# A change to a kernel

A Trainium2 kernel in raw Bass. Each change is traced through the code before it is run; then its result is given, and at the end why.

## The inputs

From the reference program:

~~~python
D_MODEL = 1024
BATCH = 1
SEQ = 512
DEPTH = 2
CHUNK = 64
EPS = 1e-6
NEG_INF = -1e30
ATTN_HEADS = 8
ATTN_KV_HEADS = 2
ATTN_GROUP = ATTN_HEADS // ATTN_KV_HEADS
ATTN_HEAD_DIM = 64
ATTN_WIDTH = ATTN_HEADS * ATTN_HEAD_DIM
ATTN_KV_WIDTH = ATTN_KV_HEADS * ATTN_HEAD_DIM
WINDOW = 128
WINDOW_CHUNKS = WINDOW // CHUNK
BAND = WINDOW_CHUNKS * CHUNK
NUM_BUCKETS = 32
MAX_DISTANCE = 128
POOL_WIDTH = D_MODEL // 2
POOL_WINDOWS = (2, 4, 8, 16)
POOL_GROUPS = len(POOL_WINDOWS)
POOL_GROUP_DIM = POOL_WIDTH // POOL_GROUPS
SSM_WIDTH = D_MODEL
SSM_HEAD_DIM = 64
SSM_HEADS = SSM_WIDTH // SSM_HEAD_DIM
SSM_GROUPS = 4
SSM_HEADS_PER_GROUP = SSM_HEADS // SSM_GROUPS
SSM_STATE = 128
SSM_CONV = 4
SSM_CHUNK = CHUNK
SSM_CONV_DIM = SSM_WIDTH + 2 * SSM_GROUPS * SSM_STATE
N_BRANCHES = 3
IN_WIDTH = sum(IN_SPLITS)
kernel_name = "hybrid_gated_streaming_block"
_drawn_inputs = setup_inputs
def setup_inputs(seed: int = 0) -> dict:
    key = jax.random.key(seed)
    ks = jax.random.split(key, 24)
    f32 = jnp.float32
    def nrm(k, shape, sc):
        return jax.random.normal(k, shape, f32) * sc
    dt0 = jnp.exp(jax.random.uniform(ks[12], (DEPTH, SSM_HEADS), f32, float(np.log(1e-3)), float(np.log(1e-1))))
    return {
        'x': nrm(ks[0], (BATCH, SEQ, D_MODEL), 1.0),
        'c': nrm(ks[1], (BATCH, D_MODEL), 1.0),
        'w_ada': nrm(ks[2], (DEPTH, D_MODEL, 3 * D_MODEL), 0.5 * D_MODEL ** -0.5),
        'b_ada': nrm(ks[3], (DEPTH, 3 * D_MODEL), 0.02),
        'norm_w': 1.0 + nrm(ks[4], (DEPTH, D_MODEL), 0.02),
        'w_in': nrm(ks[5], (DEPTH, D_MODEL, IN_WIDTH), D_MODEL ** -0.5),
        'rel_bias': nrm(ks[6], (NUM_BUCKETS, ATTN_HEADS), 0.5),
        'attn_sinks': nrm(ks[7], (DEPTH, ATTN_HEADS), 1.0),
        'pool_w': nrm(ks[8], (DEPTH, POOL_GROUPS, POOL_GROUP_DIM, POOL_GROUP_DIM), POOL_GROUP_DIM ** -0.5),
        'pool_scale': 1.0 + nrm(ks[9], (DEPTH, POOL_WIDTH), 0.1),
        'conv_w': nrm(ks[10], (DEPTH, SSM_CONV, SSM_CONV_DIM), SSM_CONV ** -0.5),
        'conv_b': nrm(ks[11], (DEPTH, SSM_CONV_DIM), 0.02),
        'dt_bias': dt0 + jnp.log(-jnp.expm1(-dt0)),
        'a_log': jnp.log(jax.random.uniform(ks[13], (DEPTH, SSM_HEADS), f32, 1.0, 16.0)),
        'd_skip': 1.0 + nrm(ks[14], (DEPTH, SSM_HEADS), 0.1),
        'ssm_norm_w': 1.0 + nrm(ks[15], (DEPTH, SSM_WIDTH), 0.02),
        'w_pa': nrm(ks[16], (DEPTH, ATTN_WIDTH, D_MODEL), ATTN_WIDTH ** -0.5),
        'w_pb': nrm(ks[17], (DEPTH, POOL_WIDTH, D_MODEL), POOL_WIDTH ** -0.5),
        'w_pc': nrm(ks[18], (DEPTH, SSM_WIDTH, D_MODEL), SSM_WIDTH ** -0.5),
        'w_out': nrm(ks[19], (DEPTH, D_MODEL, D_MODEL), D_MODEL ** -0.5),
        'final_norm_w': 1.0 + nrm(ks[20], (D_MODEL,), 0.02),
    }
def setup_inputs(seed=0):
    import zlib
    import numpy as np
    out = dict(_drawn_inputs(seed))
    spreads = {}
    factors = {'norm_w': 6.944,
     'rel_bias': 4.758,
     'attn_sinks': 8.0,
     'pool_scale': 4.02,
     'conv_b': 64.0,
     'd_skip': 200.0,
     'ssm_norm_w': 192.149,
     'final_norm_w': 27.304,
     'a_log': 2.864}
    for name, (base, spread) in spreads.items():
        noise = np.random.default_rng([zlib.crc32(name.encode()), seed]).standard_normal(out[name].shape)
        drawn = base * np.exp(spread * noise) if base else spread * noise
        out[name] = __import__('jax').numpy.asarray(drawn.astype(out[name].dtype))
    for name, factor in factors.items():
        out[name] = (out[name] * factor).astype(out[name].dtype)
    return out
~~~

## The kernel

This version passes the check below. Parts that the changes do not touch are left out, as marked.

~~~python
from contextlib import ExitStack
import numpy as np
import concourse.bass as bass
from concourse import mybir
F32 = mybir.dt.float32
F32R = mybir.dt.float32r
ALU = mybir.AluOpType
ACT = mybir.ActivationFunctionType
AX_X = mybir.AxisListType.X
ds = bass.ds
P = 128
SEQ, D, DEPTH = 512, 1024, 2
CHUNK = 64
PAIR = 2 * CHUNK
PAIRS = SEQ // PAIR
KT = D // P
EPS = 1e-6
HEADS, KV, HD = 8, 2, 64
# ... lines 19 to 23 left out
BT_ = PW // P
SH, SG, SP_, SN = 16, 4, 64, 128
HPG = SH // SG
CONV = 4
CONV_DIM = D + 2 * SG * SN
CT = CONV_DIM // P
# ... lines 30 to 32 left out
COL_GL = COL_DT + SH
U_QKV, U_GA, U_Z, U_XBC, U_MIX, U_B, U_C, U_OUT, COUPLES = 0, 3, 5, 9, 17, 29, 37, 45, 49
MIX = 3
V_BADA, V_NORM, V_PSC, V_CB, V_CW, V_SNW = 0, 24, 32, 36, 52, 116
# ... lines 37 to 43 stand in the diff
    rel = np.arange(-(2 * CHUNK - 1), CHUNK)
    half = BUCKETS // 2
    n = np.abs(rel)
    exact = half // 2
# ... lines 48 to 61 left out
def build(nc, x, c, w_ada, b_ada, norm_w, w_in, rel_bias, attn_sinks, pool_w, pool_scale, conv_w, conv_b, dt_bias,
# ... lines 63 to 71 left out
    out_t = out.rearrange("b (t p) n -> (b p) t n", p=P)
    with ExitStack() as ctx:
        def sb(name, shape, dt=F32):
            return ctx.enter_context(nc.sbuf_tensor(name, shape, dt))
        def sem(name):
            return ctx.enter_context(nc.semaphore(name))
        def sem2(name):
            return [sem(f"{name}{b}") for b in range(2)]
        xT = sb("xT", [P, KT, SEQ])
        h_hi = sb("h_hi", [P, KT, SEQ], F32R)
        h_lo = sb("h_lo", [P, KT, SEQ], F32R)
# ... lines 83 to 85 left out
        w_hi = sb("w_hi", [P, 2, KT, P], F32R)
        w_lo = sb("w_lo", [P, 2, KT, P], F32R)
# ... lines 88 to 96 left out
        cols = sb("cols", [P, DEPTH, V_ROWS])
        gmul = sb("gmul", [P, KT])
        fcol = sb("fcol", [P, 2 * KT])
# ... lines 100 to 106 left out
        sm = sb("sm", [P, 5, HEADS])
# ... lines 108 to 117 left out
        step_rows = nc.dram_tensor("step_rows", [PAIRS, SH, PAIR], F32).ap()
        exp_rows = nc.dram_tensor("exp_rows", [PAIRS, SH, PAIR], F32).ap()
# ... lines 120 to 128 left out
        sum_sq = buf_b
        g_log, g_inv, g_tmp = buf_r[:, 0:512], buf_x[:, 0:512], buf_x[:, 512:1024]
        main = [ctx.enter_context(nc.psum_tensor(f"main{b}", [P, SEQ], F32)) for b in range(2)]
# ... lines 132 to 137 stand in the diff
        s_hi = sem2("w_hi_done")
        s_tile, s_evac = sem2("tile_product"), sem2("tile_evacuated")
        s_first, s_head = sem("first_rows_of_out_tile"), sem("first_rows_of_first_couple")
# ... lines 141 to 147 left out
        s_xsq = sem("x_squared")
        s_rT, s_cols, s_cact = sem("rows_transposed"), sem("cols_done"), sem("silu_c_done")
        s_xT, s_xc = sem("x_transposed"), sem("x_copied")
        s_ada = [sem(f"ada_loaded{b}") for b in range(8)]
        s_adau = sem("ada_used")
        s_prod, s_padd, s_xca = sem("ada_scaled"), sem("ada_added"), sem("x_copied_by_act")
        s_adam, s_mod = sem("ada_summed"), sem("mod_done")
# ... lines 155 to 159 left out
        rms = tuple(sem(f"rms_{n}") for n in ("mean", "root", "done", "spread"))
# ... lines 161 to 183 left out
        s_fn, s_fT, s_out = sem("final_scaled"), sem("final_transposed"), sem("out_written")
        s_fc = [sem(f"final_copied{t}") for t in range(PAIRS)]
# ... lines 186 to 195 left out
        q_mean, q_root, q_inv, q_tmp = sm[:, 2, 0:4], sm[:, 2, 4:8], sm[:, 3, 0:4], sm[:, 3, 4:8]
        def heads_of(buf, h, n):
            return buf.rearrange("p (h n) -> p h n", h=h, n=n)
        stage_x = xbc[:, 0:8, :].rearrange("p a b -> p (a b)").rearrange("p (t n) -> p t n", n=D)
# ... lines 200 to 206 left out
        quarter_slab = [t.rearrange("p (k n) -> p k n", n=2 * D // QUARTERS) for t in
                        (zs[:, :, :].rearrange("p a b -> p (a b)"), big[:, 0:4 * D])]
        quarter_acc = [buf_d[:, 0:512], buf_d[:, 512:1024]]
        scaled = [buf_b, buf_x[:, 0:512], buf_x[:, 512:1024]]
# ... lines 211 to 216 left out
        def is_wide(l, u):
            return l == 0 and u in (1, 2)
# ... lines 219 to 229 left out
        def wait_raw(eng, l, u, b, half):
            if l == 0 and u < U_GA:
                eng.wait_ge(s_rawx[u][half], 16)
            else:
                eng.wait_ge(s_raw[b], (l * COUPLES + u - 2) * 16)
# ... lines 235 to 237 left out
        @block.sync
        def _(sp):
            sp.dma_start(stage_e[0:KT, :], c.rearrange("b (a p) -> (b a) p", p=P)).then_inc(s_crow, 16)
# ... lines 241 to 252 stand in the diff
                                     cols_[:, :, w, q * n:(q + 1) * n]).then_inc(s_ada[q % 2 * 4 + g], 16)
            def ada_slab(half, k, n):
                cols_ = w_ada_t[1, k, :, 0:2 * D].rearrange("p (w n) -> p w n", n=D)
                sp.dma_start(half_slab[n % 4].rearrange("p (w n) -> p w n", n=SEQ),
                             cols_[:, :, half * SEQ:(half + 1) * SEQ]).then_inc(s_ada[n % 4], 16)
            def load(l, u, b, w, col, kt=KT):
                if (l, u) == (0, U_GA):
                    for e in range(2):
                        sp.wait_ge(s_split[e], part_count(0, 0, 1, e))
                else:
                    sp.wait_ge(s_split[b], (l * COUPLES + u) * 2)
                sp.dma_start(raw[:, b, 0:kt, :], w[l, :, 0:kt, col:col + P]).then_inc(s_raw[b], 16)
            def wide(half):
                cut = slice(half * BT_, (half + 1) * BT_)
                for u in range(U_GA):
                    sp.dma_start(couple_raw[u][:, cut, :], w_in_t[0, :, cut, u * 2 * P:(u + 1) * 2 * P]
                                 ).then_inc(s_rawx[u][half], 16)
            for t in range(PAIRS):
                sp.dma_start(stage_x[:, t, :], x_t[:, t, :]).then_inc(s_xrow[t], 16)
            quarter(0)
            wide(0)
            quarter(1)
            wide(1)
            quarter(2)
            quarter(3)
            with nc.allow_non_contiguous_dma("three tables of 32 values"):
                for i, src in enumerate((dt_bias, a_log, d_skip)):
                    sp.dma_start(hpar[:, i, :], src.rearrange("l h -> h l")).then_inc(s_small, 16)
            sp.dma_start(sm[:, 0:DEPTH, :], attn_sinks.unsqueeze(0).broadcast_to([P, DEPTH, HEADS])
                         ).then_inc(s_small, 16)
# ... lines 283 to 285 left out
            def section(l, first, n, w, col, after_two=None):
# ... lines 287 to 295 left out
            for l in range(DEPTH):
# ... lines 297 to 310 left out
                for par, half, e in np.ndindex(2, 2, 2):
# ... lines 312 to 314 left out
                    dst = heads_of(buf_s[par * CHUNK:(par + 1) * CHUNK, :], HEADS, P)
# ... lines 316 to 330 left out
                def decay_rows(p):
                    for half in range(2):
                        first = step_rows.offset + (p * SH + half * SH // 2) * PAIR
                        sp.dma_start(decay[half], bass.AP(tensor=step_rows.tensor, offset=first,
                                                          ap=[[0, P], [1, SH // 2 * PAIR]])).then_inc(s_srow[half], 16)
                for p in range(0, PAIRS):
# ... lines 337 to 346 left out
                    if p < PAIRS - 1:
# ... lines 348 to 352 left out
                        for e in range(2):
                            first = exp_rows.offset + ((p + 1) * SH + e) * PAIR
# ... lines 355 to 357 left out
                def next_slab(l, half, k):
                    n = half * KT + k
                    if l + 1 < DEPTH:
                        sp.wait_ge(s_yz, (l + 1) * PAIRS)
                        if n >= 4:
                            sp.wait_ge(s_adau, ADA0 + n - 3)
# ... lines 364 to 367 left out
                    next_slab(l, 0, m)
                for m in range(0, KT):
                    load(l, m + U_C, 0, w_in_t, m * P + (COL_GL + 2 * D))
# ... lines 371 to 380 stand in the diff
            def alone(ins):
                ins.then_inc(s_c0, 1)
                filled[0] += 1
# ... lines 384 to 390 left out
            for h in range(SH // 2):
                cut = seg0[:, h * P:(h + 1) * P]
# ... lines 393 to 395 left out
            def split_half(l, u, b, half, kt=KT):
                raw_b, hi_b, lo_b = w_bufs(l, u, b)
                cut = slice(half * BT_, (half + 1) * BT_)
                pool.wait_ge(s_hi[b], part_count(l, u, half, b) if kt == KT else (l * COUPLES + u) * 2 + 2)
                nc.gpsimd.tensor_tensor(lo_b[:, cut, :], raw_b[:, cut, :], hi_b[:, cut, :].bitcast(F32), ALU.subtract
                                        ).then_inc(s_split[b], 2 * BT_ // kt)
            def split(l, u, b, kt=KT):
                for half in range(kt // BT_):
                    split_half(l, u, b, half, kt)
            def section(l, first, n, kt1=KT):
                for j in range(0, n):
# ... lines 407 to 428 stand in the diff
                for u in range(U_GA if l == 0 else 0, U_GA + 1):
                    split(l, u, 0)
                    split(l, u, 1)
                pool.wait_ge(s_tile[0], l * COUPLES + 2)
# ... lines 433 to 439 left out
                for p in range(0, PAIRS):
# ... lines 441 to 448 left out
                    nc.gpsimd.tensor_tensor(sq[:, :, 0], sq[:, :, 0], sq[:, :, 1], ALU.add).then_inc(s_ysum, 1)
                section(l, U_B, KT, BT_)
                section(l, U_C, COUPLES - U_C)
        @block.tensor
        def _(pe):
            def mm(o, a, b_, start=True, stop=True):
# ... lines 455 to 461 stand in the diff
                    if ready is not None:
                        pe.wait_ge(ready, l * KT + k + 1)
                    mm(main[b][:, :], hi_b[:, k, :], rhs_hi[:, k0 + k, :], k == 0, False)
                    mm(main[b][:, :], hi_b[:, k, :], rhs_lo[:, k0 + k, :], False, False)
                    last = mm(main[b][:, :], lo_b[:, k, :], rhs_hi[:, k0 + k, :], False, k == kt - 1)
                last.then_inc(s_tile[b], 1)
            def out_part(l, b, k0, k1):
                u, ps = U_OUT, (main[0][:, :], psB[:, 0:512])[b]
                if (k0, b) == (0, 0):
                    pe.wait_ge(s_evac[b], l * COUPLES + u)
# ... lines 472 to 481 left out
            def h_tile(l, u, b, ready=None):
                tile(l, u, b, h_hi, h_lo, ready=ready)
            def to_rows(k):
                pe.wait_ge(s_fn, k + 1)
                for t, ps in enumerate((psA, psB, psC)):
                    last = nc.tensor.transpose(ps[:, k * P:(k + 1) * P], zs[:, k, t * P:(t + 1) * P], ident[:, :])
                if k == KT - 1:
                    last.then_inc(s_fT, 1)
            def sum_squares(l, ps):
# ... lines 491 to 498 stand in the diff
                last.then_inc(s_stat, 1)
            def spread(ps, sems, n):
                pe.wait_ge(sems[2], n)
                for t in range(4):
                    last = mm(ps[:, t * P:(t + 1) * P], q_inv[:, t:t + 1].broadcast_to([P, P]), ident[:, :])
                last.then_inc(sems[3], 1)
            pe.wait_ge(s_ident, 1)
            pe.wait_ge(s_crow, 16)
            nc.tensor.transpose(main[0][:, 0:KT], stage_e[0:KT, :], ident[0:KT, 0:KT]).then_inc(s_cT, 1)
            pe.wait_ge(s_const, 1)
            def x_rows(t):
                ps = psA if t % 2 == 0 else psB
                pe.wait_ge(s_xrow[t], 16)
                if t >= 2:
                    pe.wait_ge(s_xc, t - 1)
                for k in range(KT):
                    last = nc.tensor.transpose(ps[:, k * P:(k + 1) * P], stage_x[:, t, k * P:(k + 1) * P],
# ... lines 516 to 532 stand in the diff
                for i in range(KT):
                    for e in range(2):
                        last = mm(psC1[e * 64:(e + 1) * 64, 256 + 2 * i:258 + 2 * i],
                                  ident[0:SH, 2 * i + e:2 * i + e + 1].broadcast_to([SH, 64]), hpar[:, 2, :])
                last.then_inc(s_ds, 1)
            def wide_part(i, k0, k1):
                u, b = WIDE[i]
                _, hi_b, lo_b = w_bufs(0, u, b)
                for k in range(k0, k1):
# ... lines 542 to 544 left out
                    mm(wide_ps[i], hi_b[:, k, :], h_lo[:, k, :], False, False)
                    last = mm(wide_ps[i], lo_b[:, k, :], h_hi[:, k, :], False, k == KT - 1)
                if k1 == KT:
# ... lines 548 to 550 left out
            pe.wait_ge(s_rows, 16 * N_ROWS)
            for l in range(DEPTH):
                nc.tensor.transpose(main[0][:, l * P:l * P + V_ROWS], stage_v[0:V_ROWS, l, :],
# ... lines 554 to 569 stand in the diff
                    i, e, kv = h // 2, h % 2, h // GROUP
                    c0 = (e * BT_ + i) * P
                    rows = slice(e * HD, (e + 1) * HD)
# ... lines 573 to 577 left out
                    mm(psA[0:64, c0:c0 + 64], q0, k_t[:, own:own + CHUNK])
# ... lines 579 to 635 left out
            def pool_mm(l, p):
                pe.wait_ge(s_pool, l * PAIRS + p + 1)
                pe.wait_ge(s_stu, l * (PAIRS - 1) + min(p + 1, PAIRS - 1))
                mm(psC0, poolw[:, p, :], pooled).then_inc(s_pm, 1)
# ... lines 640 to 645 left out
            for l in range(DEPTH):
                if l == 0:
                    h_tile(l, 2, 1)
                else:
                    for b in range(2):
                        pe.wait_ge(s_split[b], l * COUPLES * 2 + 2)
                        pe.wait_ge(s_evac[b], l * COUPLES)
# ... lines 653 to 665 stand in the diff
                    h_tile(l, u, 0)
                    h_tile(l, u, 1)
                pe.wait_ge(s_dts, l + 1)
                for k in range(KT):
                    mm(psC0[0:3 * SH, :], dt_w[:, k, :], h_hi[:, k, :], k == 0, False)
                    last = mm(psC0[0:3 * SH, :], dt_w[:, k, :], h_lo[:, k, :], False, k == KT - 1)
                last.then_inc(s_dtp, 1)
# ... lines 673 to 680 stand in the diff
                pe.wait_ge(s_gsu[1], (l + 1) * (KT // 2))
                for j in range(KT):
                    last = mm(psB[:, j:j + 1], gate_acc[:, j * P:(j + 1) * P], ones[:, 0:1])
                last.then_inc(s_gsm, 1)
                pe.wait_ge(s_dg, l + 1)
                for t in range(PAIRS):
                    nc.tensor.transpose(psC0[:, t * SH:(t + 1) * SH], buf_d[0:SH, t * P:(t + 1) * P],
                                        ident[0:SH, 0:SH])
                mm(psC0[:, P:P + PAIRS * SH], ones[0:SH, 0:1].broadcast_to([SH, P]), buf_w[0:SH, 0:PAIRS * SH]).then_inc(s_dtT, 1)
# ... lines 690 to 730 left out
                for k0, k1 in ((0, KT - 2), (KT - 2, KT)):
                    for b in range(2):
                        out_part(l, b, k0, k1)
                for u in range(U_OUT + 1, COUPLES):
                    for b in range(2):
                        h_tile(l, u, b)
                        if l == DEPTH - 1:
# ... lines 738 to 750 stand in the diff
                last = nc.tensor.transpose(main[k // BT_][:, k % BT_ * P:(k % BT_ + 1) * P],
                                           zs[:, k, t * P:(t + 1) * P], ident[:, :])
            last.then_inc(s_fT, 1)
        @block.scalar
        def _(act):
            def f(o, i, func, **kw):
                return nc.scalar.activation(o, i, func, **kw)
            def w_hi_half(l, u, b, half, kt=KT, free=None):
                raw_b, hi_b, _ = w_bufs(l, u, b)
                if free is not None:
                    act.wait_ge(*free)
                elif not is_wide(l, u):
                    act.wait_ge(s_tile[b], 1 if (l, u) == (0, 3) else l * COUPLES + u)
                wait_raw(act, l, u, b, half)
                k = half * BT_
                f(hi_b[:, k:k + BT_, :], raw_b[:, k:k + BT_, :], ACT.Copy).then_inc(s_hi[b], 2 * BT_ // kt)
# ... lines 767 to 769 left out
            def squares(j, base, l=None, updated=None):
                for b in range(2):
# ... lines 772 to 778 left out
                    act.wait_ge(s_evac[b], updated)
                    act.wait_ge(s_sum, base // KT * (KT - 1) + j * 2)
                    f(misc[:, b, :], at(xT, j * 2 + b), ACT.Square, scale=D ** -0.5).then_inc(s_sq, 1)
            def seed(sems, n):
                act.wait_ge(sems[0], n)
                f(q_root, q_mean, ACT.Sqrt).then_inc(sems[1], 1)
            act.wait_ge(s_cT, 1)
            f(fcol[:, 0:KT], main[0][:, 0:KT], ACT.Silu).then_inc(s_cact, 1)
            for first, src in ((V_BADA, b_ada), (V_NORM, norm_w), (V_PSC, pool_scale), (V_CB, conv_b),
                               (V_SNW, ssm_norm_w)):
                n = src.shape[1] // P
                act.dma_start(stage_v[first:first + n, :, :], src.rearrange("l (a p) -> a l p", p=P)
# ... lines 791 to 795 left out
            def x_square(t):
                act.wait_ge(s_xrow[t], 16)
                f(x_sq[t], stage_x[:, t, :], ACT.Square, scale=D ** -0.5, accum_out=sm[:, 4, t:t + 1]).then_inc(s_xsq, 1)
# ... lines 799 to 838 stand in the diff
            act.wait_ge(s_small, 16 * N_SMALL)
            f(hpar[:, 3, :], hpar[:, 1, :], ACT.Exp).then_inc(s_ea0, 1)
            for i, (u, b) in enumerate(WIDE):
                act.wait_ge(s_tile[b], u + 1)
                f(qkv[:, i], wide_ps[i], ACT.Copy).then_inc(s_evac[b], 1)
                if i < 2:
                    w_hi_part(0, U_GA, b)
            act.wait_ge(s_tile[1], U_GA)
            f(qkv[:, 5], main[1][:, :], ACT.Copy).then_inc(s_evac[1], 1)
            for l in range(DEPTH):
                lcol = cols[:, l]
                if l > 0:
                    w_hi_part(l, 0, 1)
                    for k in range(KT):
                        h_high(l, k)
                        if k == KT - 2:
                            for b in range(2):
                                w_hi_half(l, 1, b, 0, free=(s_head, l))
                def evac(u, b, dst, func, kt=KT):
# ... lines 858 to 864 stand in the diff
                            evac(u, b, qkv[:, 2 * u + b], ACT.Copy)
                act.wait_ge(s_evac[0], l * COUPLES + 3)
                for e in range(2):
# ... lines 868 to 876 left out
                f(buf_w[0:SH, 0:512], buf_d[0:SH, 512:1024], ACT.Exp, scale=-1.0).then_inc(s_dte, 1)
# ... lines 878 to 883 left out
                def evac_z(j, b):
                    act.wait_ge(s_tile[b], l * COUPLES + j + (U_Z + 1))
                    f(at(zs, j * 2 + b), main[b][:, :], ACT.Silu).then_inc(s_evac[b], 1)
# ... lines 887 to 893 left out
                for p in range(0, PAIRS):
                    def first_tap(i):
# ... lines 896 to 899 left out
                        act.wait_ge(s_tile[b], l * COUPLES + p * 2 + (U_XBC + i // 2 + 1))
                        f(cvb[:, b, :], main[b][:, :], ACT.Identity, bias=lcol[:, ds(p * 4 + (V_CB + i), 1)],
                          scale=lcol[:, ds(p * 4 + (V_CW + (CONV - 1) * CT + i), 1)]).then_inc(s_cv, 1)
                    def conv_silu(i):
                        b = i % 2
                        act.wait_ge(s_evac[b], l * COUPLES + p * 2 + (U_XBC + i // 2 + 1))
# ... lines 906 to 912 left out
                    f(sm[:, 3, :], sm[:, 3, :], ACT.Exp).then_inc(s_ex, 1)
# ... lines 914 to 918 left out
                    f(buf_w, psB[:, :], ACT.Copy).then_inc(s_pTc, 1)
# ... lines 920 to 922 left out
                for p in range(0, PAIRS):
                    u = p * MIX + U_MIX
                    def sigmoid(m):
                        w_hi_part(l, u + (2 + m), 0)
                        act.wait_ge(s_tile[0], l * COUPLES + u + (2 + m))
                        act.wait_ge(s_evac[1], l * COUPLES + u + (1 + m))
                        f(gate, main[0][:, :], ACT.Sigmoid).then_inc(s_evac[0], 1)
                    w_hi_part(l, u, 1)
                    act.wait_ge(s_tile[0], l * COUPLES + u + 1)
                    f(u_sb[p], main[0][:, :], ACT.Copy).then_inc(s_evac[0], 1)
# ... lines 933 to 936 left out
                    if p < PAIRS - 1:
                        act.wait_ge(s_btr, l * (PAIRS - 1) + p + 1)
                        act.wait_ge(s_yb, l * PAIRS + p)
                        f(buf_b, psC1, ACT.Copy).then_inc(s_btk, 1)
# ... lines 941 to 944 left out
                    f(buf_x.rearrange("p (i n) -> p i n", n=PAIR), xbc[:, 0:KT, ds(p * PAIR, PAIR)], ACT.Square,
                      scale=(D // SG) ** -0.5).then_inc(s_ysq, 1)
                    act.wait_ge(s_yb32, l * PAIRS + p + 1)
                    f(at(y_hi, p + BT_), buf_b, ACT.Copy).then_inc(s_ybh, 1)
                    sigmoid(1)
                    act.wait_ge(s_yn, l * PAIRS + p + 1)
                    f(g_log, psC1, ACT.Ln, bias=eps[:, 0:1]).then_inc(s_glog, 1)
                    act.wait_ge(s_glog, l * PAIRS + p + 1)
                    f(g_inv, g_log, ACT.Exp, scale=-0.5).then_inc(s_gseed, 1)
                def gate_tile(u):
                    act.wait_ge(s_tile[0], l * COUPLES + u + 1)
                    act.wait_ge(s_evac[1], l * COUPLES + u)
                    f(gate, main[0][:, :], ACT.Sigmoid).then_inc(s_evac[0], 1)
                def yc_hi(k):
                    f(at(y_hi, k), at(xbc, k), ACT.Copy, scale=lcol[:, ds(k + V_SNW, 1)]).then_inc(s_ych, 1)
# ... lines 960 to 981 left out
                def merged_hi(k):
                    act.wait_ge(s_acc, l * 2 * KT + k + (KT + 1))
                    f(at(h_hi, k), at(merged, k), ACT.Copy).then_inc(s_mh, 1)
# ... lines 985 to 987 left out
                w_hi_half(l, U_OUT + 1, 0, 0, free=(s_first, l + 1))
                merged_hi(KT - 1)
                for j in range(0, KT // 2 - 1):
                    squares(j, l * KT, l, l * COUPLES + j + (U_OUT + 1))
                squares(KT // 2 - 1, l * KT, None, (l + 1) * COUPLES)
# ... lines 993 to 1000 stand in the diff
            tt, ts_, stt = nc.vector.tensor_tensor, nc.vector.tensor_scalar, nc.vector.scalar_tensor_tensor
            def add_squares(j, b, base):
# ... lines 1003 to 1037 stand in the diff
                    ts_(ada_acc[half], half_slab[n % 4], fcol[:, k:k + 1], None, ALU.mult).then_inc(s_adau, 1)
                else:
                    dve.wait_ge(s_adau, ADA0 + n)
                    stt(ada_acc[half], half_slab[n % 4], fcol[:, k:k + 1], ada_acc[half], ALU.mult, ALU.add
                        ).then_inc(s_adau, 1)
            def modulation(l, sums, k0, k1):
                n = k1 - k0
                m_ = mod[:, l].rearrange("p (w k) -> p w k", w=2)[:, :, k0:k1]
# ... lines 1046 to 1049 left out
            def half_mod(l, half):
                dve.wait_ge(s_adam, QUARTERS + half + 1)
                modulation(l, psB[:, half * SEQ:half * SEQ + KT], half * BT_, (half + 1) * BT_)
            def quarter_mod(q):
                dve.wait_ge(s_adam, q + 1)
                modulation(0, quarter_ps[q][:, q * QUARTERS:(q + 1) * QUARTERS], 2 * q, 2 * q + 2)
            def h_32(l, k):
                if k >= 4:
                    dve.wait_ge(s_h, l * KT + k - 3)
                stt(h_tmp[k % 4], xT[:, k], mod[:, l, KT + k:KT + k + 1], psC0, ALU.mult, ALU.mult).then_inc(s_h32, 1)
            def h_low(l, k):
                dve.wait_ge(s_hhi, l * KT + k + 1)
                stt(h_lo[:, k], h_tmp[k % 4], mod[:, l, k:k + 1], h_hi[:, k].bitcast(F32), ALU.add, ALU.subtract
                    ).then_inc(s_h, 1)
            def x_copy(t):
                ps = psA if t % 2 == 0 else psB
                dve.wait_ge(s_xT, t + 1)
                nc.vector.tensor_copy(xT[:, :, t * P:(t + 1) * P], ps[:, :].rearrange("p (k n) -> p k n", n=P)
                                      ).then_inc(s_xc, 1)
# ... lines 1069 to 1078 stand in the diff
                    dve.wait_ge(s_xc, 2)
                    dve.wait_ge(s_xca, 2)
                h_32(0, 2 * q)
# ... lines 1082 to 1087 stand in the diff
            for l in range(DEPTH):
                nc.vector.tensor_copy(sink[:, l, :].rearrange("p (e i) -> p e i", e=2),
                                      sm[:, l, :].rearrange("p (i e) -> p e i", e=2))
            dve.wait_ge(s_ea0, 1)
            ch.link(ts_(hpar[:, 3, :], hpar[:, 3, :], -1.0, None, ALU.mult))
            for l in range(DEPTH):
                lcol, gskip = cols[:, l], dskip[:, l]
                if l > 0:
                    dve.wait_ge(rms[3], l + 1)
# ... lines 1097 to 1108 left out
                tt(v, v, psC0[2 * SH:3 * SH, :], ALU.add).then_inc(s_dtx, 1)
                dve.wait_ge(s_dte, l + 1)
                ts_(u_, e_, 1.0, None, ALU.add).then_inc(s_dtu, 1)
# ... lines 1112 to 1120 left out
                for c_ in range(PAIRS):
                    cut = slice(c_ * PAIR, (c_ + 1) * PAIR)
# ... lines 1123 to 1150 left out
                for b in range(2):
                    dve.wait_ge(s_evac[b], l * COUPLES + U_Z)
                def conv_taps(p, i):
                    b = i % 2
                    dve.wait_ge(s_cv, l * CT + p * 4 + (i + 1))
                    for tap in range(CONV - 2, -1, -1):
# ... lines 1157 to 1162 left out
                        else:
                            ins.then_inc(s_evac[b], 1)
                def attention(p):
# ... lines 1166 to 1174 left out
                    tt(sm[:, 3, :], at(sink, l), sm[:, 0, :], ALU.subtract).then_inc(s_nm, 1)
# ... lines 1176 to 1200 left out
                def seg_sums(p):
                    for half in range(2):
                        dve.wait_ge(s_srow[half], (l * PAIRS + p + 1) * 16)
                        nc.vector.tensor_tensor_scan(out=decay[half], data0=decay[half], data1=seg0[:, :],
                                                     initial=NEG_INF, op0=ALU.add, op1=ALU.max).then_inc(s_diff, 1)
                def mix(p):
# ... lines 1207 to 1209 left out
                    def merge_a(m):
                        dve.wait_ge(s_pool, l * PAIRS + p + 1)
                        dve.wait_ge(s_tile[1], l * COUPLES + u + (2 + m))
                        dve.wait_ge(s_evac[0], l * COUPLES + u + (2 + m))
                        tt(at(merged, p * 2 + m), main[1][:, :], gate, ALU.mult).then_inc(s_evac[1], 1)
# ... lines 1215 to 1237 left out
                    dve.wait_ge(s_evac[0], l * COUPLES + u + 1)
# ... lines 1239 to 1246 left out
                    tt(pooled[:, 0:16], few, u_sb[p][:, 0:16], ALU.subtract).then_inc(s_pool, 1)
# ... lines 1248 to 1251 left out
                    if p < PAIRS - 1:
                        dve.wait_ge(s_st, l * (PAIRS - 1) + p + 1)
                        if p == 0:
                            nc.vector.tensor_copy(buf_s, psC[:, :]).then_inc(s_stu, 1)
                        else:
                            ch.link(tt(s_h, s_h, decb[:, p].unsqueeze(2).broadcast_to(per_head), ALU.mult))
                            tt(buf_s, buf_s, psC[:, :], ALU.add).then_inc(s_stu, 1)
# ... lines 1259 to 1270 left out
                    tt(xbc[:, 0:KT, tok], xbc[:, 0:KT, tok], zs[:, :, tok], ALU.mult).then_inc(s_yz, 1)
                    dve.wait_ge(s_pm, l * PAIRS + p + 1)
                    dve.wait_ge(s_evac[1], l * COUPLES + u + 1)
                    stt(buf_b, psC0, lcol[:, col_at(p + V_PSC)], pgate, ALU.mult, ALU.mult).then_inc(s_yb32, 1)
                    dve.wait_ge(s_ybh, l * PAIRS + p + 1)
                    tt(at(y_lo, p + BT_), buf_b, at(y_hi, p + BT_).bitcast(F32), ALU.subtract).then_inc(s_yb, 1)
# ... lines 1277 to 1281 left out
                    stt(g_tmp, psC1, EPS, g_tmp, ALU.add, ALU.mult).then_inc(s_gread, 1)
# ... lines 1283 to 1290 left out
                def merge(branch, m):
# ... lines 1292 to 1294 left out
                    dve.wait_ge(s_tile[1], l * COUPLES + u + 1)
                    dve.wait_ge(s_evac[0], l * COUPLES + u + 1)
                    tt(buf_r[:, 0:512], main[1][:, :], gate, ALU.mult).then_inc(s_evac[1], 1)
                    dve.wait_ge(s_evac[1], l * COUPLES + u + 1)
                    tt(at(merged, m), at(merged, m), buf_r[:, 0:512], ALU.add).then_inc(s_acc, 1)
# ... lines 1300 to 1303 left out
                def merged_lo(k):
                    dve.wait_ge(s_mh, l * KT + k + 1)
                    tt(at(h_lo, k), at(merged, k), at(h_hi, k).bitcast(F32), ALU.subtract).then_inc(s_m, 1)
# ... lines 1307 to 1327 left out
                for j in range(0, KT // 2):
                    for b in range(2):
                        dve.wait_ge(s_tile[b], l * COUPLES + j + (U_OUT + 1))
                        k = j * 2 + b
                        stt(at(xT, k), psB[:, 0:512] if k == 1 else main[b][:, :], gmul[:, k:k + 1], at(xT, k), ALU.mult, ALU.add
                            ).then_inc(s_evac[b], 1)
                        if l == DEPTH - 1:
                            dve.wait_ge(s_evac[b], l * COUPLES + j + (U_OUT + 1))
                            ts_(zs[:, k, :], xT[:, k], fcol[:, KT + k:KT + k + 1], None, ALU.mult).then_inc(s_fn, 1)
# ... lines 1337 to 1342 left out
            dve.wait_ge(rms[2], DEPTH + 1)
            dve.wait_ge(s_fT, 1)
            ts_(stage_x[:, 1, :], psB[:, :], q_inv[:, 1:2], None, ALU.mult).then_inc(s_fc[1], 1)
# ... lines 1346 to 1348 left out
            last.then_inc(s_fc[3], 1)
# ... lines 1350 to 1368 left out
~~~

## The check

Each version is built for the chip and then run in the instruction-level simulator with its race detector on. The run must end, and the outputs must be finite and agree with the reference within bounds. A version can fail by a data race, a semaphore race, a deadlock, NaN or inf, wrong values, a read of memory that it has not written, or a refusal by the build. The simulator fills memory that was never written with NaN and refuses most reads of bytes that still belong to an earlier tile.

## Change 1, to the kernel above

~~~diff
--- before.py
+++ after.py
@@ -37,7 +37,9 @@
 V_ROWS = 124
 WIDE = [(0, 0), (0, 1), (1, 0), (1, 1), (2, 0)]
 QUARTERS = 4
-ADA0 = KT + 3 * 5
+OWN = 3
+ADAQ = KT - OWN + 1
+ADA0 = QUARTERS * ADAQ
 BANDW = 192
 DTW = KT * 3 * SH
 def rel_buckets():
@@ -132,6 +134,7 @@
         psA = ctx.enter_context(nc.psum_tensor("psA", [P, 1024], F32))
         psB = ctx.enter_context(nc.psum_tensor("psB", [P, 1024], F32))
         psC = ctx.enter_context(nc.psum_tensor("psC", [P, 1024], F32))
+        psA_halves = psA[:, 0:512], psA[:, 512:1024]
         psC0, psC1 = psC[:, 0:512], psC[:, 512:1024]
         s_raw, s_split = sem2("raw_loaded"), sem2("w_split")
         s_rawx = [[sem(f"raw_wide_loaded{u}{half}") for half in range(2)] for u in range(3)]
@@ -241,12 +244,11 @@
             def quarter(q):
                 n = D // QUARTERS
                 for g in range(KT // 2):
-                    if q == 2:
-                        sp.wait_ge(s_adau, 2 * g + 2)
-                    if q == 3 and g < 2:
-                        sp.wait_ge(s_prod, 2 * g + 2)
-                    if q == 3 and g >= 2:
-                        sp.wait_ge(s_adau, KT + (2 if g == 2 else 5))
+                    if q >= 2:
+                        if g < 2:
+                            sp.wait_ge(s_prod, (q - 2) * OWN + 2 + g)
+                        if g > 0:
+                            sp.wait_ge(s_adau, (q - 2) * ADAQ + (1, 3, ADAQ)[g - 1])
                     cols_ = w_ada_t[0, 2 * g:2 * g + 2, :, 0:2 * D].rearrange("k p (w n) -> p k w n", n=D)
                     for w in range(2):
                         sp.dma_start(quarter_slab[q % 2][:, 2 * g:2 * g + 2, w * n:(w + 1) * n],
@@ -371,10 +373,14 @@
                     load(l, m + U_C, 1, w_pc_t, m * P)
                     next_slab(l, 1, m)
                 section(l, U_OUT, KT, w_out_t, 0)
-            for t in range(PAIRS):
+            for half in range(2):
+                cut = slice(half * 512, (half + 1) * 512)
+                sp.wait_ge(s_fc[0], half + 1)
+                sp.dma_start(out_t[:, 0, cut], stage_x[:, 0, cut]).then_inc(s_out, 16)
+            for t in range(1, PAIRS):
                 sp.wait_ge(s_fc[t], 1)
                 sp.dma_start(out_t[:, t, :], stage_x[:, t, :]).then_inc(s_out, 16)
-            sp.wait_ge(s_out, 16 * PAIRS)
+            sp.wait_ge(s_out, 16 * (PAIRS + 1))
         @block.gpsimd
         def _(pool):
             filled = [0]
@@ -407,22 +413,19 @@
                     split(l, first + j, 0)
                     split(l, first + j, 1, kt1)
             def add_products(q):
-                for k in range(1, BT_):
-                    pool.wait_ge(s_prod, (q - 1) * BT_ + k + 1)
+                for k in range(1, OWN):
+                    pool.wait_ge(s_prod, q * OWN + k + 1)
                     if k > 1:
-                        pool.wait_ge(s_padd, (q - 1) * (BT_ - 1) + k - 1)
-                    nc.gpsimd.tensor_tensor(scaled[0], scaled[0], scaled[2 - k % 2], ALU.add).then_inc(s_padd, 1)
+                        pool.wait_ge(s_padd, q * (OWN - 1) + k - 1)
+                    nc.gpsimd.tensor_tensor(scaled[0], scaled[0], scaled[k], ALU.add).then_inc(s_padd, 1)
             for l in range(DEPTH):
                 if l == 0:
-                    for u, b in WIDE[:3]:
+                    add_products(0)
+                    for u, b in WIDE:
                         split_half(l, u, b, 0)
                     add_products(1)
-                    for u, b in WIDE[3:]:
-                        split_half(l, u, b, 0)
-                    for u, b in WIDE[:2]:
-                        split_half(l, u, b, 1)
                     add_products(2)
-                    for u, b in WIDE[2:]:
+                    for u, b in WIDE:
                         split_half(l, u, b, 1)
                     add_products(3)
                     split(l, 2, 1)
@@ -455,7 +458,7 @@
                 return nc.tensor.matmul(o, a, b_, start=start, stop=stop)
             def tile(l, u, b, rhs_hi, rhs_lo, k0=0, kt=KT, ready=None):
                 _, hi_b, lo_b = w_bufs(l, u, b)
-                pe.wait_ge(s_evac[b], 1 if is_wide(l, u) else l * COUPLES + u)
+                pe.wait_ge(s_evac[b], 1 if is_wide(l, u) else l * COUPLES + (0 if u == 1 else u))
                 for k in range(kt):
                     if k % BT_ == 0:
                         pe.wait_ge(s_split[b], (l * COUPLES + u) * 2 + (k + BT_) * 2 // kt)
@@ -491,8 +494,6 @@
                 pe.wait_ge(s_sum, (l + 1) * (KT - 1))
                 for t in range(PAIRS):
                     mm(ps[:, t:t + 1], sum_sq[:, t * P:(t + 1) * P], ones[:, 0:1], t == 0, False)
-                if l == DEPTH - 1:
-                    to_rows(KT - 1)
                 pe.wait_ge(s_sq, (l + 1) * KT)
                 for t in range(PAIRS):
                     last = mm(ps[:, t:t + 1], misc[:, 1, t * P:(t + 1) * P], ones[:, 0:1], False, t == PAIRS - 1)
@@ -516,17 +517,18 @@
                                                ident[:, :])
                 last.then_inc(s_xT, 1)
             def quarter_sums(q):
-                pe.wait_ge(s_adau, KT + 5 * q)
+                pe.wait_ge(s_adau, (q + 1) * ADAQ)
                 for j in range(QUARTERS):
                     last = mm(quarter_ps[q][:, q * QUARTERS + j:q * QUARTERS + j + 1], quarter_acc[q % 2][:, j * P:(j + 1) * P],
                               ones[:, 0:1])
                 last.then_inc(s_adam, 1)
-            def half_sums(half):
+            def half_sums(half, j0=0, j1=KT):
                 pe.wait_ge(s_adau, ADA0 + (half + 1) * KT)
-                for j in range(KT):
+                for j in range(j0, j1):
                     last = mm(psB[:, half * SEQ + j:half * SEQ + j + 1], ada_acc[half][:, j * P:(j + 1) * P],
                               ones[:, 0:1])
-                last.then_inc(s_adam, 1)
+                if j1 == KT:
+                    last.then_inc(s_adam, 1)
             def small_tables():
                 pe.wait_ge(s_small, 16 * N_SMALL)
                 mm(psC1[0:HEADS, 0:BANDW], stage_rel, stage_hot)
@@ -554,16 +556,20 @@
                                     ident[0:V_ROWS, 0:V_ROWS])
             nc.tensor.transpose(main[0][:, 2 * P:2 * P + 2 * KT], stage_e[0:2 * KT, :],
                                 ident[0:2 * KT, 0:2 * KT]).then_inc(s_rT, 1)
-            spread(psC0, rms, 1)
             quarter_sums(0)
             pe.wait_ge(s_cols, 2)
+            spread(psC0, rms, 1)
+            pe.wait_ge(s_xc, 2)
             pe.wait_ge(s_xca, 2)
             for q in range(QUARTERS):
                 for i in range(5):
+                    if (q, i) in ((1, 4), (2, 4)):
+                        quarter_sums(q + 1)
                     wide_part(i, 2 * q, 2 * q + 2)
-                    if (q, i) in ((0, 2), (1, 3), (2, 3)):
-                        quarter_sums(q + 1)
-            small_tables()
+                if q == 0:
+                    quarter_sums(1)
+                if q == 2:
+                    small_tables()
             def scores(l, p):
                 pe.wait_ge(s_nm, l * PAIRS + p)
                 for h in range(HEADS):
@@ -653,13 +659,15 @@
                     for k in range(KT):
                         pe.wait_ge(s_hhi, l * KT + k + 1)
                         for b in range(2):
-                            mm(main[b][:, :], w_hi[:, b, k, :], h_hi[:, k, :], k == 0, False)
-                            mm(main[b][:, :], w_lo[:, b, k, :], h_hi[:, k, :], False, False)
+                            mm(psA_halves[b], w_hi[:, b, k, :], h_hi[:, k, :], k == 0, False)
+                            mm(psA_halves[b], w_lo[:, b, k, :], h_hi[:, k, :], False, False)
                         pe.wait_ge(s_h, l * KT + k + 1)
                         for b in range(2):
-                            last = mm(main[b][:, :], w_hi[:, b, k, :], h_lo[:, k, :], False, k == KT - 1)
+                            last = mm(psA_halves[b], w_hi[:, b, k, :], h_lo[:, k, :], False, k == KT - 1)
                             if k == KT - 1:
                                 last.then_inc(s_tile[b], 1)
+                        if k == 0:
+                            half_sums(1)
                         if k == BT_ - 1:
                             last.then_inc(s_head, 1)
                 for u in range(U_GA if l == 0 else 1, U_GA + 1):
@@ -673,8 +681,7 @@
                 for u in range(U_GA + 1, U_XBC):
                     h_tile(l, u, 0)
                     h_tile(l, u, 1)
-                for b in range(2):
-                    pe.wait_ge(s_evac[b], l * COUPLES + U_XBC)
+                pe.wait_ge(s_evac[1], l * COUPLES + U_GA)
                 for t in range(PAIRS):
                     last = nc.tensor.transpose(psC1[:, t * P:(t + 1) * P], qkv[:, 5, t * P:(t + 1) * P], ident[:, :])
                 last.then_inc(s_vT, 1)
@@ -738,13 +745,14 @@
                             pe.wait_ge(s_evac[1], l * COUPLES + U_OUT + 1)
                             to_rows(2 * (u - U_OUT) + b - 2)
                 if l + 1 < DEPTH:
+                    half_sums(0, 0, BT_)
                     sum_squares(l, psC0)
-                    half_sums(0)
+                    half_sums(0, BT_, KT)
                     spread(psC0, rms, l + 2)
-                    half_sums(1)
             to_rows(KT - 2)
             pe.wait_ge(s_evac[0], DEPTH * COUPLES)
             sum_squares(DEPTH - 1, main[0])
+            to_rows(KT - 1)
             pe.wait_ge(rms[0], DEPTH + 1)
             t = PAIRS - 1
             for k in range(KT):
@@ -799,40 +807,46 @@
             f(sm[:, 4, 4:5], eps[:, 0:1], ACT.Sqrt)
             for t in range(PAIRS):
                 x_square(t)
-            seed(rms, 1)
-            for t in range(2, PAIRS):
-                act.wait_ge(s_xT, t + 1)
-                f(xT[:, :, t * P:(t + 1) * P], (psA, psB)[t % 2][:, :].rearrange("p (k n) -> p k n", n=P), ACT.Copy
-                  ).then_inc(s_xca, 1)
-            act.wait_ge(s_rT, 1)
-            f(cols[:, :, :], main[0][:, 0:2 * P].rearrange("p (l n) -> p l n", l=DEPTH)[:, :, 0:V_ROWS], ACT.Copy
-              ).then_inc(s_cols, 1)
-            f(fcol[:, KT:2 * KT], main[0][:, 2 * P + KT:2 * P + 2 * KT], ACT.Copy).then_inc(s_cols, 1)
+            def x_out():
+                for t in range(2, PAIRS):
+                    act.wait_ge(s_xT, t + 1)
+                    f(xT[:, :, t * P:(t + 1) * P], (psA, psB)[t % 2][:, :].rearrange("p (k n) -> p k n", n=P), ACT.Copy
+                      ).then_inc(s_xca, 1)
+                act.wait_ge(s_rT, 1)
+                f(cols[:, :, :], main[0][:, 0:2 * P].rearrange("p (l n) -> p l n", l=DEPTH)[:, :, 0:V_ROWS], ACT.Copy
+                  ).then_inc(s_cols, 1)
+                f(fcol[:, KT:2 * KT], main[0][:, 2 * P + KT:2 * P + 2 * KT], ACT.Copy).then_inc(s_cols, 1)
+                seed(rms, 1)
             def h_high(l, k):
                 act.wait_ge(s_h32, l * KT + k + 1)
                 f(h_hi[:, k], h_tmp[k % 4], ACT.Identity, bias=mod[:, l, k:k + 1]).then_inc(s_hhi, 1)
             def products(q):
-                for k in range(BT_):
+                for k in range(OWN):
                     act.wait_ge(s_ada[q % 2 * 4 + k // 2], (q // 2 + 1) * 32)
-                    if k == 0 and q > 1:
-                        act.wait_ge(s_adau, KT + (q - 2) * 5 + 4)
-                    if k == BT_ - 1:
-                        act.wait_ge(s_padd, (q - 1) * (BT_ - 1) + 1)
-                    f(scaled[2 - k % 2] if k else scaled[0], quarter_slab[q % 2][:, k], ACT.Copy,
-                      scale=fcol[:, k:k + 1]).then_inc(s_prod, 1)
-            for u, b in WIDE:
+                    if q > 0:
+                        if k == 0:
+                            act.wait_ge(s_adau, (q - 1) * ADAQ + 4)
+                        else:
+                            act.wait_ge(s_padd, (q - 1) * (OWN - 1) + k)
+                    f(scaled[k], quarter_slab[q % 2][:, k], ACT.Copy, scale=fcol[:, k:k + 1]).then_inc(s_prod, 1)
+            products(0)
+            x_out()
+            for u, b in WIDE[:4]:
                 w_hi_half(0, u, b, 0)
-            products(1)
             h_high(0, 0)
             h_high(0, 1)
-            for u, b in WIDE:
+            w_hi_half(0, 2, 0, 0)
+            products(1)
+            for u, b in WIDE[:2]:
+                w_hi_half(0, u, b, 1)
+            h_high(0, 2)
+            h_high(0, 3)
+            for u, b in WIDE[2:]:
                 w_hi_half(0, u, b, 1)
             products(2)
-            h_high(0, 2)
-            h_high(0, 3)
-            products(3)
             h_high(0, 4)
             h_high(0, 5)
+            products(3)
             w_hi_part(0, 2, 1)
             h_high(0, 6)
             h_high(0, 7)
@@ -858,7 +872,7 @@
                     for half in range(1 if u == 0 else 0, kt // BT_):
                         w_hi_half(l, u + 1, b, half, kt)
                     act.wait_ge(s_tile[b], l * COUPLES + u + 1)
-                    f(dst, main[b][:, :], func).then_inc(s_evac[b], 1)
+                    f(dst, psA_halves[b] if u == 0 else main[b][:, :], func).then_inc(s_evac[b], 1)
                 if l > 0:
                     for u in range(U_GA):
                         for b in range(2):
@@ -993,8 +1007,10 @@
                 seed(rms, l + 2)
             act.wait_ge(rms[2], DEPTH + 1)
             act.wait_ge(s_fT, 1)
-            for t, ps in ((0, psA), (2, psC)):
-                f(stage_x[:, t, :], ps[:, :], ACT.Copy, scale=q_inv[:, t:t + 1]).then_inc(s_fc[t], 1)
+            for half in range(2):
+                cut = slice(half * 512, (half + 1) * 512)
+                f(stage_x[:, 0, cut], psA[:, cut], ACT.Copy, scale=q_inv[:, 0:1]).then_inc(s_fc[0], 1)
+            f(stage_x[:, 2, :], psC[:, :], ACT.Copy, scale=q_inv[:, 2:3]).then_inc(s_fc[2], 1)
         @block.vector
         def _(dve):
             ch = Chain(dve, s_dve)
@@ -1003,35 +1019,36 @@
                 dve.wait_ge(s_sq, base + j * 2 + (b + 1))
                 tt(sum_sq, sum_sq, misc[:, b, :], ALU.add).then_inc(s_sum, 1)
                 dve.wait_ge(s_sum, base // KT * (KT - 1) + j * 2 + (b + 1))
-            def inverse_root(sems, summed, count, n, ps, q_tmp=q_tmp):
+            def mean_square(sems, summed, count, ps):
                 dve.wait_ge(summed, count)
                 ts_(q_mean, ps[:, 0:4], EPS, None, ALU.add).then_inc(sems[0], 1)
+            def root_of(sems, n, q_tmp=q_tmp):
                 dve.wait_ge(sems[1], n)
                 ch.link(nc.vector.reciprocal(q_inv, q_root))
                 ch.link(stt(q_tmp, q_inv, -0.5, q_inv, ALU.mult, ALU.mult))
                 ch.link(tt(q_tmp, q_tmp, q_mean, ALU.mult))
                 stt(q_inv, q_tmp, 1.5, q_inv, ALU.add, ALU.mult).then_inc(sems[2], 1)
-            def use_quarter(q):
-                done = KT + (q - 1) * 5 if q else 0
-                first = BT_ if q else 0
-                for k in range(first, KT):
+            def inverse_root(sems, summed, count, n, ps, q_tmp=q_tmp):
+                mean_square(sems, summed, count, ps)
+                root_of(sems, n, q_tmp)
+            def use_rows(q, k0, k1):
+                for k in range(k0, k1):
                     dve.wait_ge(s_ada[q % 2 * 4 + k // 2], (q // 2 + 1) * 32)
                     part = quarter_slab[q % 2][:, k]
+                    done = q * ADAQ + k - OWN
+                    if k == KT - 2:
+                        dve.wait_ge(s_padd, (q + 1) * (OWN - 1))
+                        dve.wait_ge(s_adau, done)
+                        tt(psC1, psC1, scaled[0], ALU.add).then_inc(s_adau, 1)
+                    if k >= KT - 2:
+                        done += 1
                     if done:
                         dve.wait_ge(s_adau, done)
-                    if q and k == KT - 1:
-                        dve.wait_ge(s_padd, q * (BT_ - 1))
-                        tt(psC1, psC1, scaled[0], ALU.add).then_inc(s_adau, 1)
-                        done += 1
-                        dve.wait_ge(s_adau, done)
-                    if k == first:
+                    if k == OWN:
                         ts_(psC1, part, fcol[:, k:k + 1], None, ALU.mult).then_inc(s_adau, 1)
                     else:
                         stt(psC1 if k < KT - 1 else quarter_acc[q % 2], part, fcol[:, k:k + 1], psC1, ALU.mult, ALU.add
                             ).then_inc(s_adau, 1)
-                    done += 1
-                    if (q, k) == (0, 1):
-                        inverse_root(rms, s_xsq, PAIRS, 1, sm[:, 4])
             def use_slab(half, k, n):
                 dve.wait_ge(s_ada[n % 4], 64 + (n // 4 + 1) * 16)
                 if k == 0:
@@ -1069,10 +1086,15 @@
             dve.wait_ge(s_cact, 1)
             x_copy(0)
             x_copy(1)
+            use_rows(0, OWN, OWN + 1)
+            mean_square(rms, s_xsq, PAIRS, sm[:, 4])
+            use_rows(0, OWN + 1, KT)
+            root_of(rms, 1)
             for q in range(QUARTERS):
-                use_quarter(q)
                 if q == 0:
                     dve.wait_ge(s_cols, 2)
+                elif q < QUARTERS - 1:
+                    use_rows(q + 1, OWN, OWN + 2)
                 quarter_mod(q)
                 if q == 0:
                     dve.wait_ge(rms[3], 1)
@@ -1082,6 +1104,10 @@
                 h_32(0, 2 * q + 1)
                 h_low(0, 2 * q)
                 h_low(0, 2 * q + 1)
+                if q == 0:
+                    use_rows(1, OWN, KT)
+                elif q < QUARTERS - 1:
+                    use_rows(q + 1, OWN + 2, KT)
             dve.wait_ge(s_ds, 1)
             nc.vector.tensor_copy(stage_band, psC1[0:HEADS, 0:BANDW]).then_inc(s_bndc, 1)
             nc.vector.tensor_copy(dskip[:, :, :], psC1[:, 256:256 + 2 * KT].rearrange("p (i l) -> p l i", l=DEPTH))
~~~

### Trace

1. Hunks in order.
   - Constants: OWN=3, ADAQ=8-3+1=6, ADA0=24 (was 23).
   - `psA_halves` names the two banks of psA.
   - SP `quarter`: new waits on `s_prod` and `s_adau` for reuse of `quarter_slab`.
   - SP tail: row tile 0 is written in two halves; `s_out` target becomes 80.
   - Pool: `add_products` now covers 0..3 with two adds each.
   - PE: `tile` evac wait for u=1; `to_rows(KT-1)` moved; `quarter_sums`, `half_sums` and `small_tables` moved; `spread` after `quarter_sums(0)`; layer 1 couple 0 goes into psA; the v-transpose wait is reduced.
   - ACT: `products(0)` precedes `x_out`; `seed` comes last in it; evac from psA; stage_x tile 0 in halves.
   - DVE: `mean_square`/`root_of` split; `use_rows` replaces `use_quarter`.

2. DVE count for one quarter. k=3: `done`=6q, then +1. k=4: waits 6q+1. k=5: waits 6q+2. k=6: `done`=6q+3, the `tt` with `scaled[0]` raises it to +4, the `stt` waits +4 and gives +5. k=7: waits 6q+5, gives 6q+6. Four quarters give 24 = ADA0, and `quarter_sums(q)` waits (q+1)*6. The counts agree.

3. Slab reuse, q=2. g=0 waits `s_prod` 2 (rows 0,1). g=1 waits `s_prod` 3 and `s_adau` 1 (rows 2,3). g=2 waits 3 (rows 4,5). g=3 waits 6 (rows 6,7). q=3 adds 3 and 6. Every reader of the old rows has counted before the DMA overwrites them.

4. The `scaled` buffers. ACT k=0 for q waits `s_adau` (q-1)*6+4, the DVE read of `scaled[0]`. k=1 and k=2 wait `s_padd` (q-1)*2+1 and +2, Pool's reads of those buffers. Pool waits q*3+2, then q*3+3 and its own previous add. DVE waits (q+1)*2. The handoffs of the data close.

5. Can the start deadlock? PE `quarter_sums(0)` needs `s_adau` 6, hence Pool's two adds, hence ACT `products(0)`, which needs only `s_ada`. ACT then runs `x_out`; PE has issued the x transposes and `s_rT`, whose `s_xc` waits come from DVE's two earlier copies. `seed` then waits `rms[0]` from `mean_square`. Quarter 1: ACT converts all first halves, Pool splits them, and `add_products(1)` follows `products(1)`. Quarter 2: `products(2)` follows `h_high(0,3)`, which needs `quarter_mod(1)`, hence `s_adau` 12. Quarter 3: `products(3)` waits 16. `s_small` DMAs follow quarter(3), whose last wait is 12. No cycle appears.

6. PSUM around the moves. `small_tables` writes psC1 after `quarter_sums(3)` has waited 24, so DVE's last psC1 read is done. `quarter_acc[q%2]` is rewritten at k=7 of quarter q+2, after `quarter_mod(q)` has waited `s_adam`. The definitions of `quarter_ps` and `wide_ps` are left out.

7. Layer 1. `tile` for u=1 waits 49: main is free because couple 0 is in psA; `evac` takes psA at u=0, and u=2 waits 51. `half_sums(0,0,4)` writes psB's first bank; PE has already run tile u=46 with `s_evac[1]` at 46, so DVE's read of that bank for k==1 is past. Only `j1 == KT` raises `s_adam`, so the values stay 5 and 6. DVE's place for `half_mod(1)` is left out, so whether it comes after `h_low(1,0)` cannot be read.

8. The v transposes now wait `s_evac[1]` at 49l+3, which is qkv[:,5]. Is psC1 free of DVE's table copies? Tile u=8 already waited `s_evac` at 8, and those z evacuations follow ACT's dt Exp, which stands behind DVE's later write of `buf_d`. That seems to close it, the exact ACT wait being left out.

9. Tail: two increments of `s_fc[0]` meet waits 1 and 2; five DMAs give 80. `to_rows(7)` after `sum_squares` writes psA, psB and psC, while the statistics lie in main[0]; `s_fT` still follows all of it.

10. Operands of the moved `products(0)`: `scale=fcol[:, k:k + 1]`. Who writes fcol[:,0:8], and what orders the read? ACT itself writes it: `f(fcol[:, 0:KT], main[0][:, 0:KT], ACT.Silu).then_inc(s_cact, 1)`. DVE waits `s_cact`; no printed ACT line does.

11. Before the change the order came indirectly: ACT first waited `s_xT` 3; PE's x_rows(2) waits `s_xc` 1; DVE's `x_copy(0)` follows `dve.wait_ge(s_cact, 1)`. So ACT's first `products` call stood behind Silu's completion. After the change ACT runs Silu, DMA issues, a Sqrt, four `x_square(t)` that wait only `s_xrow`, then `products(0)`, which waits `s_ada[0]` at 32. `s_xrow` and `s_ada` for quarter 0 come from SP DMAs with no printed wait on Silu. The chain through `s_xT` now comes too late.

12. Does ACT queue order suffice? The Trainium skill's VectorE page says that issue order does not make a same-engine read-after-write safe, and names a ScalarE result used as the next op's `scale`; it also says that an intervening op hid it on the chip, so real values are probably right here. The kernel itself treats ACT read-after-write as needing a semaphore: `act.wait_ge(s_glog, ...)` stands between `g_log` and its reader, both on ACT. By that rule the fcol read is unordered. Lines 791 to 795 are left out and could hold a wait; none is printed.

13. Weighing. The counters, slab reuse and bank moves hold. The one unclosed access is ACT's read of fcol in `products(0)` against its own Silu write, which lost its `s_xT` chain. It is met early and on every schedule that the detector analyses. A lesser doubt is the hidden place of `half_mod(1)`, a possible deadlock. The forecast is a data race report on fcol, with real weight left for a pass if a hidden wait or queue order covers it.

Verdict before the run: it fails with a data race (chance of passing: 42 in 100).

### Result

The version failed with a data race.

~~~text
RaceCondition: Single-core race (core 0)
READ(fcol) without proper synchronization with prior op WRITE(fcol) which is Activation instruction #1, but this READ is only synchronized with Activation instructions through #0.
Prior Instruction I-7565 : ACT Activation wait:S[c_transposed]>=1 out=[dt.float32@fcol_set:[[16, 128], [1, 8]]] in=[dt.float32@main0_set:[[512, 128], [1, 8]], 0, 1, 0] func=ActivationFunctionType.Silu  update:S[silu_c_done]++1
Current Instruction I-7583 : ACT Activation wait:S[ada_loaded0]>=32 out=[dt.float32@tmp_set+5120:[[5632, 128], [1, 512]]] in=[dt.float32@zs_set:[[4096, 128], [1, 512]], 0, dt.float32@fcol_set:[[16, 128], [1, 1]], 0] func=ActivationFunctionType.Copy  update:S[ada_scaled]++1
~~~

## Trying a fix

Steps 10 to 12 found this fault: I-7583 is the first Copy of `products(0)`, reading `fcol` after waiting only on `ada_loaded0`, and I-7565 is the Silu that raises `silu_c_done`. The repair can supply a wait on `s_cact`, placed before `products(0)` so that every later product stands behind it.

~~~diff
--- before.py
+++ after.py
@@ -830,4 +830,5 @@
                             act.wait_ge(s_padd, (q - 1) * (OWN - 1) + k)
                     f(scaled[k], quarter_slab[q % 2][:, k], ACT.Copy, scale=fcol[:, k:k + 1]).then_inc(s_prod, 1)
+            act.wait_ge(s_cact, 1)
             products(0)
             x_out()
~~~

The Silu raises `s_cact` at its completion and stands earlier in the same queue, needing only `s_cT`, so the wait orders every scale read and cannot deadlock. No count changes. The first report may have hidden others: the place of `half_mod(1)` against the moved `half_sums(1)`, and the v transposes that now wait only for `U_GA`, rest on left-out lines. These leave a moderate risk. Chance of passing: 77 in 100.

The patched version passed the check.

The run confirms that `act.wait_ge(s_cact, 1)` cures the fault: the wait adds the missing order and keeps the whole change, and no other read of `fcol` at a printed place needs one. The pass also clears, under this check, the doubts that the forecast rested on left-out lines, about `half_mod(1)` and the v transposes. No hunk was tested alone, and the patched version was not run on a chip.

## Why change 1 failed

The deciding rule is the message's: ACT's own queue order does not count as synchronization, so the read needs a wait that carries Silu's completion.

In the passing kernel the first ACT call of `products` was `products(1)`. It stood behind `seed(rms, 1)`, whose wait on `rms[0]` needs DVE's `inverse_root`, which follows `dve.wait_ge(s_cact, 1)`. The change moved that cover after the first read.

Harm on a chip is not settled: a Sqrt and four `x_square` activations lie between write and read, so the values are likely right there (inferred, not run).

The trace in hindsight. The forecast was right. Steps 10 and 11 decided it, by asking who writes `fcol` and which wait carries that to ACT.

Step 10, "the moved `products(0)`": the call is new; before the change ACT made only `products(1)` to `products(3)`. Step 11, "ACT first waited `s_xT` 3": `seed(rms, 1)` came earlier and waited `rms[0]`, itself behind `s_cact`; the `s_xT` chain was a second cover. Step 12, "an intervening op hid it on the chip": the Trainium skill's VectorE page names an intervening DVE op; that ACT ops between two ACT instructions do the same is an inference.

The failing run settles that lines 791 to 795 hold no sufficient wait. The patched version then passed with the rest of the change in place, so the deadlock doubted over `half_mod(1)` in steps 7 and 13 does not occur, and the shorter wait before the v transposes in step 8 raised no report.

To carry over. When work that reads a buffer is put earlier on the engine that wrote it, look for a wait or an explicit drain before the new first read that carries the write's completion, the wait either on the writer's own semaphore or through a chain of other waits. A chain whose wait now comes after the read no longer counts, and this checker does not accept ACT's queue order in its place.
